# A change to a kernel

A Trainium2 kernel in Tile for eight cores. Each change is traced through the code before it is run; then its result is given, and at the end why.

## The inputs

From the reference program:

~~~python
D_MODEL = 1024
BATCH = 1
SEQ = 512
DEPTH = 2
CONV_CH = D_MODEL // 2
CONV_WIDTH = 31
DIFF_HEADS = 4
DIFF_HEAD_DIM = (D_MODEL // 2) // DIFF_HEADS // 2
DIFF_QK = 2 * DIFF_HEADS * DIFF_HEAD_DIM
DIFF_V = DIFF_HEADS * 2 * DIFF_HEAD_DIM
ROPE_THETA = 500000.0
ROT_DIM = DIFF_HEAD_DIM // 4
GDN_HEADS = 4
GDN_HEAD_DIM = (D_MODEL // 2) // GDN_HEADS
GDN_W = GDN_HEADS * GDN_HEAD_DIM
GDN_CONV = 4
GDN_CHUNK = 64
FOX_HEADS = 4
FOX_HEAD_DIM = (D_MODEL // 2) // FOX_HEADS
FOX_W = FOX_HEADS * FOX_HEAD_DIM
Q_BLOCK = 128
D_FF = ((8 * D_MODEL + 3 * 256 - 1) // (3 * 256)) * 256
EVEN_IN = 2 * CONV_CH + 2 * DIFF_QK + DIFF_V
ODD_IN = 4 * GDN_W + 2 * GDN_HEADS + 3 * FOX_W + FOX_HEADS
MIX_W = CONV_CH + DIFF_V
kernel_name = 'hybrid_conformer_diffattn_gdn_fox'
~~~

The reference program's inputs, by name, type and shape, before any split over the cores:

~~~text
x: bfloat16 [1, 512, 1024]
mix_norm_w: bfloat16 [2, 1024]
ffn_norm_w: bfloat16 [2, 1024]
final_norm_w: bfloat16 [1024]
w_in_even: bfloat16 [1, 1024, 2560]
conv_w: bfloat16 [1, 31, 512]
conv_b: bfloat16 [1, 512]
conv_ln_w: bfloat16 [1, 512]
conv_ln_b: bfloat16 [1, 512]
lambda_q1: bfloat16 [1, 64]
lambda_k1: bfloat16 [1, 64]
lambda_q2: bfloat16 [1, 64]
lambda_k2: bfloat16 [1, 64]
diff_subln_w: bfloat16 [1, 128]
gdn_conv_w: bfloat16 [1, 4, 1536]
w_in_odd: bfloat16 [1, 1024, 3596]
gdn_a_log: bfloat16 [1, 4]
gdn_dt_bias: bfloat16 [1, 4]
gdn_norm_w: bfloat16 [1, 128]
fox_forget_bias: bfloat16 [1, 4]
w_out: bfloat16 [2, 1024, 1024]
w_gate: bfloat16 [2, 1024, 2816]
w_up: bfloat16 [2, 1024, 2816]
w_down: bfloat16 [2, 2816, 1024]
~~~

## The kernel

This version passes the check below. Parts that the changes do not touch are left out, as marked.

~~~python
import numpy as np
import ml_dtypes
from concourse import mybir, bass
AF = mybir.ActivationFunctionType
OP = mybir.AluOpType
BF = mybir.dt.bfloat16
F32 = mybir.dt.float32
X = mybir.AxisListType.X
G8 = [list(range(8))]
ALL = ("core_a", "core_b", "hbm")
def input_shard_spec():
    return {
        "x": (None, ALL, None),
        "w_gate": (None, None, ALL),
        "w_up": (None, None, ALL),
        "w_down": (None, ALL, None),
    }
def _consts():
    p = np.arange(128)
    f = {}
    b = {}
    b["ident"] = np.eye(128)
    b["onesD"] = np.full((128, 128), 1 / 1024)
    b["dup"] = (p[:, None] % 64 == p[None, :] % 64) * 1.0
    b["ones512"] = np.full((128, 128), 1 / 512)
    b["ones128"] = np.full((128, 128), 1 / 128)
    b["cmask"] = np.where(p[None, :] <= p[:, None], 0.0, -1e9)
    sq = np.zeros((128, 64))
    pq = np.zeros((128, 64))
    sk = np.zeros((128, 64))
    pk = np.zeros((128, 64))
    for d in range(64):
        sq[d, d] = 1
        sk[64 + d, d] = 1
    for d in range(8):
        pq[d, d + 8] = 1
        pq[d + 8, d] = 1
        pk[64 + d, d + 8] = 1
        pk[64 + d + 8, d] = 1
    b["selq"], b["permq"], b["selk"], b["permk"] = sq, pq, sk, pk
    b["ropec"] = None
    b["ropes"] = None
    b["ones1"] = np.ones((128, 128))
    lo = p[:, None] > p[None, :]
    m8 = (lo & (p[:, None] // 8 == p[None, :] // 8)) * 1.0
    b["m8"], b["m8t"] = m8, m8.T
    for l in (8, 16, 32):
        m = ((p[:, None] // (2 * l) == p[None, :] // (2 * l)) & (p[:, None] % (2 * l) >= l) & (p[None, :] % (2 * l) < l)) * 1.0
        b["mt%d" % l] = m.T
    same = p[:, None] // 64 == p[None, :] // 64
    f["tri64"] = (same & (p[:, None] <= p[None, :])) * 1.0
    f["blk64"] = same * 1.0
    f["dmask"] = np.where(same & (p[:, None] <= p[None, :]), 0.0, -1e9)
    f["triones"] = np.concatenate([(p[:, None] <= p[None, :]) * 1.0, np.ones((128, 384))], 1)
    f["id2"] = np.eye(128)[:, :2]
    f["ind"] = np.stack([p < 64, p >= 64], 1) * 1.0
    pos = np.arange(512, dtype=np.float32)
    inv = (1.0 / (np.float32(500000.0) ** (np.arange(8, dtype=np.float32) / np.float32(8)))).astype(np.float32)
    ang = (pos[:, None] * inv[None, :]).astype(np.float32)
    C = np.ones((128, 512))
    S = np.zeros((128, 512))
    for half in (0, 64):
        for d in range(8):
            C[half + d] = C[half + 8 + d] = np.cos(ang[:, d])
            S[half + d] = np.sin(ang[:, d])
            S[half + 8 + d] = -np.sin(ang[:, d])
    C[:64] *= 0.125
    S[:64] *= 0.125
    b["ropec"], b["ropes"] = C, S
    return b, f
def kernel(tc, ins, outs):
    nc = tc.nc
    V, A, P, T, SY = nc.vector, nc.scalar, nc.gpsimd, nc.tensor, nc.sync
    out = outs[0]
    pid = nc.partition_id()
    h4 = pid % 4
    hi = pid // 4
    def cat(d, dtype, name):
        offs, o = {}, 0
        for k, v in d.items():
            offs[k] = (o, v.shape[1])
            o += v.shape[1]
        arr = np.ascontiguousarray(np.concatenate(list(d.values()), 1).astype(dtype))
        return offs, arr, o
    bd, fd = _consts()
    boff, barr, bn = cat(bd, ml_dtypes.bfloat16, "cb")
    foff, farr, fn = cat(fd, np.float32, "cf")
    cuts = [0, boff["dup"][0], boff["ropec"][0], boff["ones1"][0], bn]
    cbd = [nc.inline_tensor(np.ascontiguousarray(barr[:, a:b_]), name="cb_tab%d" % i) for i, (a, b_) in enumerate(zip(cuts, cuts[1:]))]
    cf_d = nc.inline_tensor(farr, name="cf_tab")
    fac_d = nc.inline_tensor(np.array([[1, 0], [0, -1]] * 4, np.float32), name="fac_tab")
    with tc.sbuf_pool(name="w", bufs=1) as wp, tc.sbuf_pool(name="s", bufs=1) as sp0, tc.psum_pool(name="ps", bufs=8) as pp:
        pools = [sp0]
        class _Top:
            def tile(self, *a, **k):
                return pools[-1].tile(*a, **k)
        sp = _Top()
        class scratch:
            def __init__(self, name):
                self.g = tc.sbuf_pool(name=name, bufs=1)
            def __enter__(self):
                pools.append(self.g.__enter__())
            def __exit__(self, *e):
                pools.pop()
                return self.g.__exit__(*e)
        def ps(shape=(128, 512), dt=F32):
            return pp.tile(list(shape), dt, tag="p", name="p")
        with tc.manual_schedule(engines={mybir.EngineType.Activation, mybir.EngineType.Pool}):
            xs = sp.tile([64, 1024], BF, name="xs")
            SY.dma_start(out=xs[:], in_=ins["x"][0])
            cbt = [wp.tile([128, b_ - a_], BF, name="cb%d" % i) for i, (a_, b_) in enumerate(zip(cuts, cuts[1:]))]
            A.dma_start(out=cbt[0][:], in_=cbd[0][:, :])
            stg0 = sp.tile([8, 128], BF, name="stg0")
            A.dma_start(out=stg0[:], in_=ins["mix_norm_w"][0].rearrange("(r p) -> r p", p=128))
            stg = sp.tile([96, 128], BF, name="stg")
            V.memset(stg[:], 0.0)
            wev = wp.tile([128, 8, 512], BF, tag="win", name="wev")
            wi = ins["w_in_even"][0].rearrange("(c p) n -> p c n", p=128)
            def ld(dst, base, n):
                SY.dma_start(out=dst, in_=wi[:, :, bass.ds(base, n)])
            ld(wev[:, :, 0:64], pid * 64 + 1024, 64)
            ld(wev[:, :, 64:128], pid * 64 + 1536, 64)
            ld(wev[:, :, 384:512], (pid // 2) * 128 + 2048, 128)
            ld(wev[:, :, 256:320], pid * 64 + 512, 64)
            ld(wev[:, :, 128:192], pid * 64, 64)
            SY.dma_start(out=cbt[1][:], in_=cbd[1][:, :])
            SY.dma_start(out=cbt[2][:], in_=cbd[2][:, :])
            cols = {}
            row = 0
            def vec(name, ap, n):
                nonlocal row
                SY.dma_start(out=stg[row : row + n, :], in_=ap)
                cols[name] = row
                row += n
            r8 = lambda a: a.rearrange("(r p) -> r p", p=128)
            cols.update(cw=64, cvb=80)
            for s in range(2):
                n = 16 - s
                SY.dma_start(out=stg[64 : 64 + n, 64 * s : 64 * s + 64], in_=ins["conv_w"][0, s : s + 2 * n - 1 : 2, bass.ds(pid * 64, 64)])
                SY.dma_start(out=stg[80:81, 64 * s : 64 * s + 64], in_=ins["conv_b"][:, bass.ds(pid * 64, 64)])
            SY.dma_start(out=stg[0:16, :], in_=ins["mix_norm_w"][:, :].rearrange("l (r p) -> (l r) p", p=128))
            SY.dma_start(out=stg[16:32, :], in_=ins["ffn_norm_w"][:, :].rearrange("l (r p) -> (l r) p", p=128))
            cols.update(mix0=0, mix1=8, ffn0=16, ffn1=24)
            row = 32
            vec("fin", r8(ins["final_norm_w"][:]), 8)
            vec("clnw", r8(ins["conv_ln_w"][0]), 4)
            vec("clnb", r8(ins["conv_ln_b"][0]), 4)
            vec("subln", ins["diff_subln_w"][:, :], 1)
            vec("gnorm", ins["gdn_norm_w"][:, :], 1)
            for t in range(3):
                vec("sc%d" % t, ins["gdn_conv_w"][0, :, bass.ds(h4 * 128 + 512 * t, 128)], 4)
            assert row <= 64
            lamv = sp.tile([128, 4, 64], BF, name="lamv")
            facr = sp.tile([128, 2], F32, name="facr")
            hp = sp.tile([128, 3], BF, name="hp")
            cf = wp.tile([128, fn], F32, name="cf")
            def late_loads():
                for i, k in enumerate(["lambda_q1", "lambda_k1", "lambda_q2", "lambda_k2"]):
                    SY.dma_start(out=lamv[:, i, :], in_=ins[k][0].partition_broadcast(128))
                SY.dma_start(out=facr[:], in_=fac_d[bass.ds(pid, 1), :][0].partition_broadcast(128))
                SY.dma_start(out=hp[:, 0:1], in_=ins["gdn_a_log"][0, bass.ds(h4, 1)].partition_broadcast(128))
                SY.dma_start(out=hp[:, 1:2], in_=ins["gdn_dt_bias"][0, bass.ds(h4, 1)].partition_broadcast(128))
                SY.dma_start(out=hp[:, 2:3], in_=ins["fox_forget_bias"][0, bass.ds(h4, 1)].partition_broadcast(128))
            def cB(k):
                o, n = boff[k]
                i = max(j for j in range(4) if cuts[j] <= o)
                return cbt[i][:, o - cuts[i] : o - cuts[i] + n]
            def cF(k):
                o, n = foff[k]
                return cf[:, o : o + n]
            ident = cB("ident")
            wout = [None, None]
            wg = [wp.tile([128, 8, 352], BF, name="wg%d" % l) for l in range(2)]
            wu = [wp.tile([128, 8, 352], BF, name="wu%d" % l) for l in range(2)]
            wd = [wp.tile([128, 3, 1024], BF, name="wd%d" % l) for l in range(2)]
            wsm = wp.tile([128, 8, 2], BF, name="wsm")
            DEP = mybir.DependencyInfo(mybir.DependencyClass.Sync, mybir.DependencyReason.DATA)
            wq = []
            def wload(dst, src):
                d = SY.dma_start(out=dst, in_=src)
                for prev in wq[-2:-1]:
                    tc.add_manual_dep(d.ins, prev.ins.name, DEP, reason="weight stream depth")
                if gate and gate[0] is not None:
                    tc.add_manual_dep(d.ins, gate[0].ins.name, DEP, reason="weight stream gate")
                wq.append(d)
            gate = []
            def load_out(l):
                wout[l] = wp.tile([128, 8, 1024], BF, tag="wout", name="wout%d" % l)
                src = ins["w_out"][l].rearrange("(c p) n -> p c n", p=128)
                for j in range(4):
                    wload(wout[l][:, 2 * j : 2 * j + 2, :], src[:, 2 * j : 2 * j + 2, :])
            def load_ffn(l):
                for j in range(2):
                    c = slice(4 * j, 4 * j + 4)
                    wload(wg[l][:, c, :], ins["w_gate"][l].rearrange("(c p) n -> p c n", p=128)[:, c, :])
                    wload(wu[l][:, c, :], ins["w_up"][l].rearrange("(c p) n -> p c n", p=128)[:, c, :])
                wload(wd[l][:, 0:2, :], ins["w_down"][l, 0:256, :].rearrange("(c p) n -> p c n", p=128))
                wload(wd[l][0:96, 2, :], ins["w_down"][l, 256:352, :])
            vc = wp.tile([128, 96], F32, name="vc")
            A.preload_act_table_set("natural_log_exp_and_others")
            def col(k, i=0):
                c = cols[k] + i
                return vc[:, c : c + 1]
            def colb(k, n, w):
                c = cols[k]
                return vc[:, c : c + n].unsqueeze(2).to_broadcast([128, n, w])
            vc0 = wp.tile([128, 8], F32, name="vc0")
            pst0 = ps((128, 8), BF)
            T.transpose(pst0[:], stg0[:], ident[0:8, 0:8])
            V.tensor_copy(vc0[:], pst0[:])
            ss2 = sp.tile([64, 2], F32, name="ss2")
            st_ = scratch("st")
            st_.__enter__()
            jk = sp.tile([64, 1024], BF, name="jk")
            A.activation(jk[:, 0:512], xs[:, 0:512], AF.Square, accum_out=ss2[:, 0:1])
            V.tensor_tensor(jk[:, 512:1024], xs[:, 512:1024], xs[:, 512:1024], op=OP.mult)
            V.reduce_sum(ss2[:, 1:2], jk[:, 512:1024], axis=X)
            rs0 = sp.tile([64, 1], F32, name="rs0")
            V.tensor_tensor(rs0[:], ss2[:, 0:1], ss2[:, 1:2], op=OP.add)
            A.activation(rs0[:], rs0[:], AF.Ln, bias=1e-6, scale=1.0 / 1024)
            A.activation(rs0[:], rs0[:], AF.Exp, scale=-0.5)
            xh = sp.tile([64, 1024], BF, name="xh")
            V.tensor_scalar(xh[:], xs[:], rs0[:], None, op0=OP.mult)
            h0s = []
            for j in range(2):
                pst = ps((128, 4, 64), BF)
                for c in range(4):
                    T.transpose(pst[:, c, :], xh[:, (4 * j + c) * 128 : (4 * j + c) * 128 + 128], ident[0:64, 0:64])
                hT = sp0.tile([128, 4, 64], BF, tag="hT%d" % j, bufs=2, name="h0T%d" % j)
                V.tensor_tensor(hT[:], pst[:], vc0[:, 4 * j : 4 * j + 4].unsqueeze(2).to_broadcast([128, 4, 64]), op=OP.mult)
                h0s.append(hT)
            st_.__exit__(None, None, None)
            cnt = [0]
            def nm(s):
                cnt[0] += 1
                return "%s_%d" % (s, cnt[0])
            def LE():
                A.preload_act_table_set("natural_log_exp_and_others")
            def SILU():
                A.preload_act_table_set("silu_and_others")
            def rsqrt_to(dst, src, scale, eps, post=0.0):
                A.activation(dst, src, AF.Ln, bias=eps, scale=scale)
                A.activation(dst, dst, AF.Exp, bias=post, scale=-0.5)
            def warm(n, src):
                p = ps()
                for _ in range(n):
                    T.matmul(p[:, 0:256], ident, src, start=True, stop=True)
            def norm(xT, wname, keep=0):
                xw = sp.tile([128, 8, 64], F32, tag="xw", bufs=1, name=nm("xw"))
                sq = sp.tile([128, 8, 64], BF, tag="nsq", bufs=1, name=nm("sq"))
                pss = ps((128, 64))
                for j in range(2):
                    h = slice(4 * j, 4 * j + 4)
                    A.activation(sq[:, h], xT[:, h], AF.Square)
                    for c in range(4 * j, 4 * j + 4):
                        T.matmul(pss[:], cB("onesD"), sq[:, c, :], start=c == 0, stop=c == 7)
                for j in range(2):
                    h = slice(4 * j, 4 * j + 4)
                    c0 = cols[wname] + 4 * j
                    V.tensor_tensor(xw[:, h], xT[:, h], vc[:, c0 : c0 + 4].unsqueeze(2).to_broadcast([128, 4, 64]), op=OP.mult)
                rs = sp.tile([128, 64], F32, tag="nrs", bufs=1, name=nm("rs"))
                rsqrt_to(rs[:], pss[:], 1.0, 1e-6)
                hs = []
                for j in range(2):
                    hT = sp.tile([128, 4, 64], BF, tag="hT%d" % j, bufs=2, name=nm("hT"))
                    V.tensor_tensor(hT[:], xw[:, 4 * j : 4 * j + 4, :], rs[:].unsqueeze(1).to_broadcast([128, 4, 64]), op=OP.mult)
                    hs.append(hT)
                if keep:
                    warm(keep, hs[0][:].rearrange("p c f -> p (c f)"))
                return hs
            def exchange(pairs, mode):
                with tc.collective(replica_groups=G8, shared_outs=[d for d, _ in pairs], sems=len(pairs)) as cc:
                    for (d, s), sem in zip(pairs, cc.sems):
                        inc = cc.remote_dma_broadcast_einops(d, s, remote_sem=sem, **mode)
                        cc.wait_inc(sem, inc, acquire=[d])
            def allgather_h(hs):
                H = [sp.tile([128, 8, 4, 64], BF, tag="H%d" % j, bufs=2, name=nm("H")) for j in range(2)]
                exchange([(H[j][:], hs[j][:]) for j in range(2)], dict(repeat="R p c f -> S p R c f"))
                return H
            def a2a(dst, src):
                exchange([(dst, src)], dict(rearrange="R p S f -> S p R f"))
            def hk(H, c):
                return H[c // 4][:, :, c % 4, :]
            def natural(pv, name):
                vT = sp.tile([128, 512], BF, name=name + "T")
                A.copy(vT[:], pv[:])
                pt = ps((128, 4, 128), BF)
                for t in range(4):
                    T.transpose(pt[:, t, :], vT[:, 128 * t : 128 * t + 128], ident)
                v = sp.tile([128, 4, 128], BF, name=name)
                V.tensor_copy(v[:], pt[:])
                return v
            def softmax_tile(src, width, fac_ap, pfx):
                nmx = sp.tile([128, 1], F32, tag=pfx + "nm", bufs=4, name="nm")
                V.reduce_max(nmx[:], src, axis=X, negate=True)
                pe = sp.tile([128, 512], BF, tag=pfx + "pe", bufs=3, name="pe")
                sm = sp.tile([128, 1], F32, tag=pfx + "sm", bufs=4, name="sm")
                A.activation(pe[:, 0:width], src, AF.Exp, bias=nmx[:], accum_out=sm[:])
                rc = sp.tile([128, 1], F32, tag=pfx + "rc", bufs=4, name="rc")
                V.reciprocal(rc[:], sm[:])
                if fac_ap is not None:
                    V.tensor_tensor(rc[:], rc[:], fac_ap, op=OP.mult)
                pn = sp.tile([128, 512], BF, tag=pfx + "pn", bufs=4, name="pn")
                V.tensor_scalar(pn[:, 0:width], pe[:, 0:width], rc[:], None, op0=OP.mult)
                return pn
            def pv_tile(t, pn, vs, po, dst, pfx):
                w = 128 * (t + 1)
                ppt = ps((128, 512), BF)
                for kb in range(t + 1):
                    T.transpose(ppt[:, kb * 128 : kb * 128 + 128], pn[:, kb * 128 : kb * 128 + 128], ident)
                pt = sp.tile([128, 512], BF, tag=pfx + "pt", bufs=2, name="pt")
                V.tensor_copy(pt[:, 0:w], ppt[:, 0:w])
                for kb in range(t + 1):
                    T.matmul(po[:, t * 128 : t * 128 + 128], vs[:, kb, :], pt[:, kb * 128 : kb * 128 + 128], start=kb == 0, stop=kb == t)
                A.copy(dst, po[:, t * 128 : t * 128 + 128])
            warm(16, h0s[0][:].rearrange("p c f -> p (c f)"))
            H = allgather_h(h0s)
            xT = sp.tile([128, 8, 64], F32, name="xT0")
            pst = ps((128, 8, 64), BF)
            for c in range(8):
                T.transpose(pst[:, c, :], xs[:, c * 128 : c * 128 + 128], ident[0:64, 0:64])
            V.tensor_copy(xT[:], pst[:])
            V.tensor_copy(wev[:, :, 320:384], wev[:, :, 256:320])
            V.tensor_copy(wev[:, :, 192:256], wev[:, :, 128:192])
            late_loads()
            yT = sp.tile([128, 8, 64], BF, name="yT0")
            last = [None]
            def proj(H, w, lo, n=128):
                p = ps((n, 512))
                for c in range(8):
                    last[0] = T.matmul(p[:], w[:, c, lo : lo + n], hk(H, c), start=c == 0, stop=c == 7)
                return p
            with scratch("m0"):
# ... lines 334 to 338 left out
                t1 = sp.tile([128, 512], BF, name="t1")
                t2 = sp.tile([128, 512], BF, name="t2")
                V.tensor_tensor(t1[:], pqk[:], cB("ropec"), op=OP.mult)
                V.tensor_tensor(t2[:], pqk[:], cB("ropes"), op=OP.mult)
                pgat = proj(H, wev, 256)
                lp = sp.tile([128, 2, 64], F32, name="lp")
                V.tensor_tensor(lp[:], lamv[:, 0::2, :], lamv[:, 1::2, :], op=OP.mult)
                ls = sp.tile([128, 2], F32, name="ls")
                V.reduce_sum(ls[:], lp[:], axis=X)
                le = sp.tile([128, 2], F32, name="le")
                A.activation(le[:], ls[:], AF.Exp)
                lam = sp.tile([128, 1], F32, name="lam")
                V.tensor_tensor(lam[:], le[:, 0:1], le[:, 1:2], op=OP.subtract)
                fac = sp.tile([128, 1], F32, name="fac")
                V.tensor_scalar(fac[:], lam[:], 0.2, facr[:, 1:2], op0=OP.add, op1=OP.mult)
                V.tensor_tensor(fac[:], fac[:], facr[:, 0:1], op=OP.add)
                sg = sp.tile([128, 512], F32, name="sg")
                A.activation(sg[:], pgat[:], AF.Tanh, scale=0.5)
                pval = proj(H, wev, 128)
                qk = []
                for n_, k_ in enumerate(("q", "k")):
                    pr = ps((64, 512))
                    T.matmul(pr[:], cB("sel" + k_), t1[:], start=True, stop=False)
                    T.matmul(pr[:], cB("perm" + k_), t2[:], start=False, stop=True)
                    r = sp.tile([64, 512], BF, name="rope%d" % n_)
                    A.copy(r[:], pr[:])
                    qk.append(r)
                LE()
                pst = ps((128, 96), BF)
                T.transpose(pst[:], stg[:], ident[0:96, 0:96])
                V.tensor_copy(vc[:], pst[:])
                subw = wp.tile([128, 1], F32, name="subw")
                V.tensor_scalar(subw[:], col("subln"), 0.8, None, op0=OP.mult)
                cdg = wp.tile([128, 16, 128], BF, name="cdg")
                for i in range(16):
                    V.tensor_scalar(cdg[:, i, :], cB("dup"), col("cw", i), 0.5, op0=OP.mult, op1=OP.mult)
                U = sp.tile([128, 544], BF, name="U")
                P.memset(U[:, 0:32], 0.0)
                P.memset(U[64:128, 541:544], 0.0)
                P.memset(U[0:64, 542:544], 0.0)
                V.scalar_tensor_tensor(U[0:64, 30:542], sg[0:64], 1.0, pval[0:64], op0=OP.add, op1=OP.mult)
                V.scalar_tensor_tensor(U[64:128, 29:541], sg[64:128], 1.0, pval[64:128], op0=OP.add, op1=OP.mult)
                pSs = []
                for t in range(4):
                    w = 128 * (t + 1)
                    pS = ps()
                    T.matmul(pS[:, 0:w], qk[0][:, t * 128 : t * 128 + 128], qk[1][:, 0:w], start=True, stop=False)
                    T.matmul(pS[:, w - 128 : w], ident, cB("cmask"), start=False, stop=True)
                    pSs.append(pS)
                pc = ps()
                def conv_mm(i0, i1):
                    for i in range(i0, i1):
                        T.matmul(pc[:], cdg[:, i, :], U[:, 2 * i : 2 * i + 512], start=i == 0, stop=i == 15)
                pns = [softmax_tile(pSs[t][:, 0 : 128 * (t + 1)], 128 * (t + 1), fac[:], "d") for t in range(4)]
                pts = []
                def ptrans(t):
                    w = 128 * (t + 1)
                    ppt = ps((128, 512), BF)
                    for kb in range(t + 1):
                        T.transpose(ppt[:, kb * 128 : kb * 128 + 128], pns[t][:, kb * 128 : kb * 128 + 128], ident)
                    pt = sp.tile([128, 512], BF, name="dpt%d" % t)
                    V.tensor_copy(pt[:, 0:w], ppt[:, 0:w])
                    pts.append(pt)
                conv_mm(0, 16)
                cs = sp.tile([128, 8, 64], BF, name="cs")
                A.activation(cs[:], pc[:].rearrange("p (s f) -> p s f", s=8), AF.Identity, bias=col("cvb"))
                cr = sp.tile([128, 8, 64], BF, name="cr")
                a2a(cr[:], cs[:])
                pv = proj(H, wev, 384)
                vT = sp.tile([128, 512], BF, name="vT")
                A.copy(vT[:], pv[:])
                for t in range(4):
                    ptrans(t)
                pvt = ps((128, 4, 128), BF)
                for t in range(4):
                    T.transpose(pvt[:, t, :], vT[:, 128 * t : 128 * t + 128], ident)
                vs = sp.tile([128, 4, 128], BF, name="vs")
                V.tensor_copy(vs[:], pvt[:])
                ds_ = sp.tile([128, 8, 64], BF, name="ds")
                po = ps((128, 8, 64))
                for t in range(4):
                    for kb in range(t + 1):
                        T.matmul(po[:, 2 * t : 2 * t + 2], vs[:, kb, :], pts[t][:, kb * 128 : kb * 128 + 128], start=kb == 0, stop=kb == t)
                A.copy(ds_[:, 0:4], po[:, 0:4])
                V.tensor_copy(ds_[:, 4:8], po[:, 4:8])
                dr = sp.tile([128, 8, 64], BF, name="dr")
                a2a(dr[:], ds_[:])
                warm(10, ds_[:, 0:4, :].rearrange("p c f -> p (c f)"))
                pm = ps((128, 64))
                for r in range(8):
                    T.matmul(pm[:], cB("onesD"), cr[:, r, :], start=r == 0, stop=r == 7)
                xc = sp.tile([128, 4, 64], F32, name="xc")
                for s in range(2):
                    q_ = slice(64 * s, 64 * s + 64)
                    V.tensor_tensor(xc[q_], cr[q_, s::2, :], pm[q_].unsqueeze(1).to_broadcast([64, 4, 64]), op=OP.subtract)
                sqc = sp.tile([128, 4, 64], BF, name="sqc")
                A.activation(sqc[:], xc[:], AF.Square)
                pvr = ps((128, 64))
                for r in range(4):
                    T.matmul(pvr[:], cB("ones512"), sqc[:, r, :], start=r == 0, stop=r == 3)
                rsc = sp.tile([128, 64], F32, name="rsc")
                rsqrt_to(rsc[:], pvr[:], 1.0, 1e-5)
                V.tensor_tensor(xc[:], xc[:], colb("clnw", 4, 64), op=OP.mult)
                V.tensor_tensor(xc[:], xc[:], rsc[:].unsqueeze(1).to_broadcast([128, 4, 64]), op=OP.mult)
                V.tensor_tensor(xc[:], xc[:], colb("clnb", 4, 64), op=OP.add)
                sgc = sp.tile([128, 4, 64], F32, name="sgc")
                V.tensor_scalar(sgc[:], xc[:], -1.0, 40.0, op0=OP.mult, op1=OP.min)
                A.activation(sgc[:], sgc[:], AF.Exp)
                A.activation(sgc[:], sgc[:], AF.Ln, bias=1.0)
                A.activation(sgc[:], sgc[:], AF.Exp, scale=-1.0)
                V.tensor_tensor(yT[:, 0:4, :], xc[:], sgc[:], op=OP.mult)
                yd = sp.tile([128, 4, 64], F32, name="yd")
                V.tensor_tensor(yd[:], dr[:, 0::2, :], dr[:, 1::2, :], op=OP.add)
                sqd = sp.tile([128, 4, 64], BF, name="sqd")
                A.activation(sqd[:], yd[:], AF.Square)
                pd = ps((128, 4, 64))
                T.matmul(pd[:], cB("ones128"), sqd[:], start=True, stop=True)
                rsd = sp.tile([128, 4, 64], F32, name="rsd")
                rsqrt_to(rsd[:], pd[:], 1.0, 1e-6)
                V.scalar_tensor_tensor(yT[:, 4:8, :], yd[:], subw[:], rsd[:], op0=OP.mult, op1=OP.mult)
            def out_proj(l, yT, xT):
                p = [ps((128, 4, 64)) for _ in range(2)]
                def mm(kc, j):
                    for f_ in range(4):
                        fc = 4 * j + f_
                        T.matmul(p[j][:, f_, :], wout[l][:, kc, fc * 128 : fc * 128 + 128], yT[:, kc, :],
                                 start=(kc == 0 and f_ == 0), stop=(kc == 7), skip_group_check=True)
# ... lines 466 to 468 left out
                xn = sp.tile([128, 8, 64], F32, tag="xn", bufs=2, name=nm("xn"))
                for j in range(2):
                    for kc in range(4, 8):
                        mm(kc, j)
                    V.tensor_tensor(xn[:, 4 * j : 4 * j + 4], p[j][:], xT[:, 4 * j : 4 * j + 4], op=OP.add)
                return xn
            wod_ = []
            sdg = wp.tile([128, 12, 128], BF, name="sdg")
            def build_sdg():
                for i in range(12):
                    P.tensor_scalar(sdg[:, i, :], ident, col("sc%d" % (i // 4), i % 4), None, op0=OP.mult)
            def load_odd():
                SY.dma_start(out=cbt[3][:], in_=cbd[3][:, :])
                SY.dma_start(out=cf[:], in_=cf_d[:, :])
                wod = wp.tile([128, 8, 512], BF, tag="win", name="wod")
                wio = ins["w_in_odd"][0].rearrange("(c p) n -> p c n", p=128)
                for j in range(3):
                    wload(wod[:, :, 128 * j : 128 * j + 128], wio[:, :, bass.ds(h4 * 128 + hi * 2056 + 512 * j, 128)])
                wload(wod[:, :, 384:512], wio[:, :, bass.ds(h4 * 128 + 1536, 128)])
                wload(wsm[:, :, 0:1], wio[:, :, bass.ds(h4 + hi * 1544 + 2048, 1)])
                wload(wsm[:, :, 1:2], wio[:, :, bass.ds(h4 + 2052, 1)])
                load_out(1)
                wod_.append(wod)
            def ffn(l, xT):
                H = allgather_h(norm(xT, "ffn%d" % l, 16))
# ... lines 494 to 507 left out
                for i in range(3):
                    g = sp.tile([128, 512], F32, tag="gs", bufs=2, name="g")
                    A.activation(g[0 : fw[i]], pg[i][:], AF.Silu)
                    a = sp.tile([128, 512], BF, tag="act%d" % i, bufs=2, name="a")
# ... lines 512 to 514 left out
                xn = sp.tile([128, 8, 64], F32, tag="xn", bufs=2, name=nm("xn"))
                rrs = [sp.tile([128, 8, 4, 64], BF, tag="rr%d" % j, bufs=1, name=nm("rr")) for j in range(2)]
                with tc.collective(replica_groups=G8, shared_outs=[r[:] for r in rrs], sems=2) as cc:
                    for j in range(2):
                        sd = sp.tile([128, 8, 4, 64], BF, tag="sd", bufs=2, name=nm("sd"))
# ... lines 520 to 531 left out
                for j in range(2):
                    p = ps((128, 4, 64))
                    for r in range(8):
                        T.matmul(p[:], ident, rrs[j][:, r], start=r == 0, stop=r == 7)
                    V.tensor_tensor(xn[:, 4 * j : 4 * j + 4, :], p[:], xT[:, 4 * j : 4 * j + 4, :], op=OP.add)
                return xn
            xT = out_proj(0, yT, xT)
            xT = ffn(0, xT)
            H = allgather_h(norm(xT, "mix1", 16))
            ms = sp.tile([128, 8, 64], BF, name="ms")
            load_ffn(1)
            wod = wod_[0]
            def small(H, n):
                p0 = ps((n, 512))
                for c in range(8):
                    T.matmul(p0[:], wsm[:, c, 0:n], hk(H, c), start=c == 0, stop=c == 7)
                s_ = sp.tile([n, 512], F32, name="smT%d" % n)
                V.tensor_copy(s_[:], p0[:])
                p = ps((128, 4, n))
                for t in range(4):
                    T.transpose(p[:, t, :], s_[:, 128 * t : 128 * t + 128], cF("id2")[0:n, 0:n])
                return p
            def logsig(x, n, nmx):
                mn = sp.tile([128, n], F32, name=nmx + "mn")
                ab = sp.tile([128, n], F32, name=nmx + "ab")
                V.tensor_scalar(mn[:], x, 0.0, None, op0=OP.min)
                V.scalar_tensor_tensor(ab[:], mn[:], 2.0, x, op0=OP.mult, op1=OP.subtract)
                A.activation(ab[:], ab[:], AF.Exp)
                A.activation(ab[:], ab[:], AF.Ln, bias=1.0)
                V.tensor_tensor(mn[:], mn[:], ab[:], op=OP.subtract)
                return mn
            def gdn():
                sl = lambda t: slice(128 * t, 128 * t + 128)
                psm = small(H, 2)
                x2 = sp.tile([128, 8], F32, name="x2")
                V.tensor_copy(x2[:, 0:4], psm[:, :, 0])
                V.tensor_scalar(x2[:, 4:8], psm[:, :, 1], hp[:, 1:2], -1.0, op0=OP.add, op1=OP.mult)
                l2 = logsig(x2[:], 8, "g")
                be = sp.tile([128, 4], F32, name="be")
                A.activation(be[:], l2[:, 0:4], AF.Exp)
                nbe = sp.tile([128, 4], F32, name="nbe")
                V.tensor_scalar(nbe[:], be[:], -1.0, None, op0=OP.mult)
                ea = sp.tile([128, 1], F32, name="ea")
                A.activation(ea[:], hp[:, 0:1], AF.Exp)
                g = sp.tile([128, 4], F32, name="g")
# ... lines 577 to 584 left out
                gc = sp.tile([128, 4], F32, name="gc")
                V.tensor_copy(gc[:], pgc[:])
                ngc = sp.tile([128, 4], F32, name="ngc")
                V.tensor_scalar(ngc[:], pgc[:], -1.0, None, op0=OP.mult)
                kd1 = sp.tile([128, 4], F32, name="kd1")
                V.tensor_tensor(kd1[:], pgl[:], gc[:], op=OP.subtract)
                A.activation(kd1[:], kd1[:], AF.Exp)
                kdm = sp.tile([128, 4, 2], F32, name="kdm")
                V.tensor_tensor(kdm[:], kd1[:].unsqueeze(2).to_broadcast([128, 4, 2]), cF("ind").unsqueeze(1).to_broadcast([128, 4, 2]), op=OP.mult)
                eg = sp.tile([128, 4], F32, name="eg")
                A.activation(eg[:], gc[:], AF.Exp)
                egl = sp.tile([128, 4, 2], F32, name="egl")
# ... lines 597 to 600 left out
                Gm = sp.tile([128, 4, 128], F32, name="Gm")
                V.tensor_tensor(Gm[:], pG[:], cF("dmask").unsqueeze(1).to_broadcast([128, 4, 128]), op=OP.add)
                dT = sp.tile([128, 4, 128], BF, name="dT")
                for t in range(4):
                    A.activation(dT[:, t, :], Gm[:, t, :], AF.Exp, bias=ngc[:, t : t + 1])
                egr = sp.tile([128, 512], BF, name="egr")
# ... lines 607 to 609 left out
                for j in range(3):
                    r = sp.tile([128, 515], BF, name="graw%d" % j)
# ... lines 612 to 616 left out
                for j in range(3):
# ... lines 618 to 620 left out
                    s_ = sp.tile([128, 512], BF, name="gs%d" % j)
# ... lines 622 to 624 left out
                zs = sp.tile([128, 512], BF, name="zs")
# ... lines 626 to 629 left out
                for j in range(2):
                    sq = sp.tile([128, 512], BF, name="gsq%d" % j)
# ... lines 632 to 634 left out
                    rn = sp.tile([128, 512], F32, name="grn%d" % j)
                    A.activation(rn[:], p[:], AF.Ln, bias=1e-6)
                    rb = sp.tile([128, 512], BF, name="grb%d" % j)
                    A.activation(rb[:], rn[:], AF.Exp, scale=-0.5, bias=(-0.5 * float(np.log(128.0)) if j == 0 else 0.0))
                    n_ = sp.tile([128, 512], BF, name="gn%d" % j)
# ... lines 640 to 648 left out
                bT = sp.tile([128, 4, 128], BF, name="bT")
                for t in range(4):
                    V.scalar_tensor_tensor(bT[:, t, :], pKK[:, t, :], nbe[:, t : t + 1], dT[:, t, :], op0=OP.mult, op1=OP.mult)
                qkm = sp.tile([128, 4, 128], BF, name="qkm")
                V.tensor_tensor(qkm[:], pQK[:], dT[:], op=OP.mult)
                def b4(a):
                    return a.unsqueeze(1).to_broadcast([128, 4, 128])
                n0T = sp.tile([128, 4, 128], BF, name="n0T")
                V.tensor_tensor(n0T[:], bT[:], b4(cB("m8t")), op=OP.mult)
                btl = {}
                for l in (8, 16, 32):
                    btl[l] = sp.tile([128, 4, 128], BF, name="bt%d" % l)
                    P.tensor_tensor(btl[l][:], bT[:], b4(cB("mt%d" % l)), op=OP.mult)
                def mm4(terms):
                    p = ps((128, 4, 128))
                    for t in range(4):
                        for i, (l_, r_) in enumerate(terms):
                            T.matmul(p[:, t, :], ident if l_ is None else l_[:, t, :], r_[:, t, :], start=i == 0, stop=i == len(terms) - 1)
                    return p
                ev = [0]
                def cp(p, name):
                    s_ = sp.tile([128, 4, 128], BF, name=name)
                    ev[0] += 1
                    if ev[0] % 2:
                        V.tensor_copy(s_[:], p[:])
                    else:
                        A.copy(s_[:], p[:])
                    return s_
# ... lines 677 to 680 left out
                t2_ = sp.tile([128, 4, 128], BF, name="t2m")
                V.tensor_tensor(t2_[:], n0[:], b4(ident), op=OP.add)
                t2T = sp.tile([128, 4, 128], BF, name="t2mT")
# ... lines 684 to 704 left out
                vk = sp.tile([128, 4, 2, 128], BF, name="vk")
                A.copy(vk[:, :, 0, :], ptv[:])
                V.tensor_tensor(vk[:, :, 1, :], ptk[:], eg[:].unsqueeze(2).to_broadcast([128, 4, 128]), op=OP.mult)
                kd = sp.tile([128, 4, 2, 128], BF, name="kd")
                for s in range(2):
                    V.tensor_tensor(kd[:, :, s, :], ptk[:], kdm[:, :, s : s + 1].to_broadcast([128, 4, 128]), op=OP.mult)
                uw = sp.tile([128, 4, 2, 128], BF, name="uw")
# ... lines 712 to 717 left out
                mneg = sp.tile([128, 8, 128], BF, name="mneg")
# ... lines 719 to 724 left out
                qe = sp.tile([128, 512], BF, name="qe")
                P.tensor_tensor(qe[:], qn[:], egr[:], op=OP.mult)
                pqh = mm4([(uw[:, :, 1, :], qkm)])
                qh = sp.tile([128, 512], BF, name="qh")
# ... lines 729 to 732 left out
                for n in range(8):
                    t, s = n // 2, n % 2
                    if n < 7:
# ... lines 736 to 739 left out
                        nS = sp.tile([128, 128], F32, name="S32_%d" % n)
                        nb = sp.tile([128, 128], BF, name="Sb_%d" % n)
# ... lines 742 to 753 left out
                    if s == 1:
                        sq = sp.tile([128, 128], BF, name="osq%d" % t)
# ... lines 756 to 758 left out
                        rs = sp.tile([128, 128], F32, name="ors%d" % t)
                        rsqrt_to(rs[:], pr[:], 1.0, 1e-6)
                        og = sp.tile([128, 128], F32, name="og%d" % t)
                        V.tensor_tensor(og[:], po[:, t, :], rs[:], op=OP.mult)
                        V.tensor_tensor(ms[:, 2 * t : 2 * t + 2, :].rearrange("p s f -> p (s f)"), og[:], zs[:, sl(t)], op=OP.mult)
            def fox():
# ... lines 765 to 768 left out
                q = sp.tile([128, 512], BF, name="fq")
                k = sp.tile([128, 512], BF, name="fk")
# ... lines 771 to 773 left out
                x1 = sp.tile([128, 4], F32, name="fx1")
# ... lines 775 to 780 left out
                cn = sp.tile([128, 512], F32, name="cn")
                V.tensor_copy(cn[:], pcn[:])
                po = ps()
                for t in range(4):
# ... lines 785 to 788 left out
                    ss = sp.tile([128, 512], F32, tag="fss", bufs=2, name="ss")
# ... lines 790 to 798 left out
            yT = sp.tile([128, 8, 64], BF, name="yT1")
# ... lines 800 to 802 left out
            xw = sp.tile([128, 8, 64], BF, tag="xw16", name="xwf")
            sq = sp.tile([128, 8, 64], BF, tag="nsq", bufs=1, name="sqf")
# ... lines 805 to 814 left out
            rsf = sp.tile([64, 1], F32, name="rsf")
            rsqrt_to(rsf[:], pss[:], 1.0, 1e-6)
            fr = [wp.tile([64, 8, 512], BF, tag="wout" if j == 0 else "win", name="fr%d" % j) for j in range(2)]
            fo = [sp.tile([64, 512], BF, name="fo%d" % j) for j in range(2)]
# ... lines 819 to 824 left out
~~~

## The check

Each version is built for the chip and then run in the instruction-level simulator with its race detector on. The run must end, and the outputs must be finite and agree with the reference within bounds. A version can fail by a data race, a semaphore race, a deadlock, NaN or inf, wrong values, a read of memory that it has not written, or a refusal by the build. The simulator fills memory that was never written with NaN and refuses most reads of bytes that still belong to an earlier tile. Tile gives a tile its slot at its first write; tiles of one tag take their slots in the order in which the code first writes them, while other ready work may be reordered; a deadlock over slots is found when the kernel is built. The race detector takes semaphore waits and drains, with what follows from them, as order. Queue order serves between TensorE's matmuls and transposes, except in the row-tile case below; on another engine it does not order a compute instruction's write after an earlier compute instruction's read, whatever the distance. It also counts as data races, when nothing orders them, two engines on one PSUM bank and 32-partition quadrant, reads included; two matmuls from different row tiles of one tiling mode into one bank and quadrant; and two Pool instructions in which different Q7 cores both read or both write the same 16 partitions, the cores being counted from each operand's start partition. A wait on an engine's compute instruction covers its earlier compute instructions. Most reads of SBUF or PSUM bytes last written under another tensor's name are refused, padding included.

## Change 1, to the kernel above

~~~diff
--- before.py
+++ after.py
@@ -85,7 +85,7 @@
     bd, fd = _consts()
     boff, barr, bn = cat(bd, ml_dtypes.bfloat16, "cb")
     foff, farr, fn = cat(fd, np.float32, "cf")
-    cuts = [0, boff["dup"][0], boff["ropec"][0], boff["ones1"][0], bn]
+    cuts = [0, boff["ones512"][0], boff["ropec"][0], boff["ones1"][0], bn]
     cbd = [nc.inline_tensor(np.ascontiguousarray(barr[:, a:b_]), name="cb_tab%d" % i) for i, (a, b_) in enumerate(zip(cuts, cuts[1:]))]
     cf_d = nc.inline_tensor(farr, name="cf_tab")
     fac_d = nc.inline_tensor(np.array([[1, 0], [0, -1]] * 4, np.float32), name="fac_tab")
@@ -112,8 +112,13 @@
             A.dma_start(out=cbt[0][:], in_=cbd[0][:, :])
             stg0 = sp.tile([8, 128], BF, name="stg0")
             A.dma_start(out=stg0[:], in_=ins["mix_norm_w"][0].rearrange("(r p) -> r p", p=128))
-            stg = sp.tile([96, 128], BF, name="stg")
-            V.memset(stg[:], 0.0)
+            stgc = sp.tile([17, 128], BF, name="stgc")
+            V.memset(stgc[:], 0.0)
+            for s in range(2):
+                n = 16 - s
+                A.dma_start(out=stgc[0:n, 64 * s : 64 * s + 64], in_=ins["conv_w"][0, s : s + 2 * n - 1 : 2, bass.ds(pid * 64, 64)])
+                A.dma_start(out=stgc[16:17, 64 * s : 64 * s + 64], in_=ins["conv_b"][:, bass.ds(pid * 64, 64)])
+            stg = sp.tile([64, 128], BF, name="stg")
             wev = wp.tile([128, 8, 512], BF, tag="win", name="wev")
             wi = ins["w_in_even"][0].rearrange("(c p) n -> p c n", p=128)
             def ld(dst, base, n):
@@ -125,6 +130,17 @@
             ld(wev[:, :, 128:192], pid * 64, 64)
             SY.dma_start(out=cbt[1][:], in_=cbd[1][:, :])
             SY.dma_start(out=cbt[2][:], in_=cbd[2][:, :])
+            lamv = sp.tile([128, 4, 64], BF, name="lamv")
+            facr = sp.tile([128, 2], F32, name="facr")
+            hp = sp.tile([128, 3], BF, name="hp")
+            cf = wp.tile([128, fn], F32, name="cf")
+            def late_loads():
+                for i, k in enumerate(["lambda_q1", "lambda_k1", "lambda_q2", "lambda_k2"]):
+                    SY.dma_start(out=lamv[:, i, :], in_=ins[k][0].partition_broadcast(128))
+                SY.dma_start(out=facr[:], in_=fac_d[bass.ds(pid, 1), :][0].partition_broadcast(128))
+                SY.dma_start(out=hp[:, 0:1], in_=ins["gdn_a_log"][0, bass.ds(h4, 1)].partition_broadcast(128))
+                SY.dma_start(out=hp[:, 1:2], in_=ins["gdn_dt_bias"][0, bass.ds(h4, 1)].partition_broadcast(128))
+                SY.dma_start(out=hp[:, 2:3], in_=ins["fox_forget_bias"][0, bass.ds(h4, 1)].partition_broadcast(128))
             cols = {}
             row = 0
             def vec(name, ap, n):
@@ -133,11 +149,7 @@
                 cols[name] = row
                 row += n
             r8 = lambda a: a.rearrange("(r p) -> r p", p=128)
-            cols.update(cw=64, cvb=80)
-            for s in range(2):
-                n = 16 - s
-                SY.dma_start(out=stg[64 : 64 + n, 64 * s : 64 * s + 64], in_=ins["conv_w"][0, s : s + 2 * n - 1 : 2, bass.ds(pid * 64, 64)])
-                SY.dma_start(out=stg[80:81, 64 * s : 64 * s + 64], in_=ins["conv_b"][:, bass.ds(pid * 64, 64)])
+            late_loads()
             SY.dma_start(out=stg[0:16, :], in_=ins["mix_norm_w"][:, :].rearrange("l (r p) -> (l r) p", p=128))
             SY.dma_start(out=stg[16:32, :], in_=ins["ffn_norm_w"][:, :].rearrange("l (r p) -> (l r) p", p=128))
             cols.update(mix0=0, mix1=8, ffn0=16, ffn1=24)
@@ -150,17 +162,6 @@
             for t in range(3):
                 vec("sc%d" % t, ins["gdn_conv_w"][0, :, bass.ds(h4 * 128 + 512 * t, 128)], 4)
             assert row <= 64
-            lamv = sp.tile([128, 4, 64], BF, name="lamv")
-            facr = sp.tile([128, 2], F32, name="facr")
-            hp = sp.tile([128, 3], BF, name="hp")
-            cf = wp.tile([128, fn], F32, name="cf")
-            def late_loads():
-                for i, k in enumerate(["lambda_q1", "lambda_k1", "lambda_q2", "lambda_k2"]):
-                    SY.dma_start(out=lamv[:, i, :], in_=ins[k][0].partition_broadcast(128))
-                SY.dma_start(out=facr[:], in_=fac_d[bass.ds(pid, 1), :][0].partition_broadcast(128))
-                SY.dma_start(out=hp[:, 0:1], in_=ins["gdn_a_log"][0, bass.ds(h4, 1)].partition_broadcast(128))
-                SY.dma_start(out=hp[:, 1:2], in_=ins["gdn_dt_bias"][0, bass.ds(h4, 1)].partition_broadcast(128))
-                SY.dma_start(out=hp[:, 2:3], in_=ins["fox_forget_bias"][0, bass.ds(h4, 1)].partition_broadcast(128))
             def cB(k):
                 o, n = boff[k]
                 i = max(j for j in range(4) if cuts[j] <= o)
@@ -196,7 +197,7 @@
                     wload(wu[l][:, c, :], ins["w_up"][l].rearrange("(c p) n -> p c n", p=128)[:, c, :])
                 wload(wd[l][:, 0:2, :], ins["w_down"][l, 0:256, :].rearrange("(c p) n -> p c n", p=128))
                 wload(wd[l][0:96, 2, :], ins["w_down"][l, 256:352, :])
-            vc = wp.tile([128, 96], F32, name="vc")
+            vc = wp.tile([128, 64], F32, name="vc")
             A.preload_act_table_set("natural_log_exp_and_others")
             def col(k, i=0):
                 c = cols[k] + i
@@ -208,6 +209,7 @@
             pst0 = ps((128, 8), BF)
             T.transpose(pst0[:], stg0[:], ident[0:8, 0:8])
             V.tensor_copy(vc0[:], pst0[:])
+            vcc = wp.tile([128, 17], F32, name="vcc")
             ss2 = sp.tile([64, 2], F32, name="ss2")
             st_ = scratch("st")
             st_.__enter__()
@@ -313,6 +315,12 @@
                 for kb in range(t + 1):
                     T.matmul(po[:, t * 128 : t * 128 + 128], vs[:, kb, :], pt[:, kb * 128 : kb * 128 + 128], start=kb == 0, stop=kb == t)
                 A.copy(dst, po[:, t * 128 : t * 128 + 128])
+            pst = ps((128, 17), BF)
+            T.transpose(pst[:], stgc[:], ident[0:17, 0:17])
+            V.tensor_copy(vcc[:], pst[:])
+            cdg = wp.tile([128, 16, 128], BF, name="cdg")
+            for i in range(16):
+                V.tensor_scalar(cdg[:, i, :], cB("dup"), vcc[:, i : i + 1], 0.5, op0=OP.mult, op1=OP.mult)
             warm(16, h0s[0][:].rearrange("p c f -> p (c f)"))
             H = allgather_h(h0s)
             xT = sp.tile([128, 8, 64], F32, name="xT0")
@@ -322,7 +330,6 @@
             V.tensor_copy(xT[:], pst[:])
             V.tensor_copy(wev[:, :, 320:384], wev[:, :, 256:320])
             V.tensor_copy(wev[:, :, 192:256], wev[:, :, 128:192])
-            late_loads()
             yT = sp.tile([128, 8, 64], BF, name="yT0")
             last = [None]
             def proj(H, w, lo, n=128):
@@ -341,17 +348,6 @@
                 V.tensor_tensor(t1[:], pqk[:], cB("ropec"), op=OP.mult)
                 V.tensor_tensor(t2[:], pqk[:], cB("ropes"), op=OP.mult)
                 pgat = proj(H, wev, 256)
-                lp = sp.tile([128, 2, 64], F32, name="lp")
-                V.tensor_tensor(lp[:], lamv[:, 0::2, :], lamv[:, 1::2, :], op=OP.mult)
-                ls = sp.tile([128, 2], F32, name="ls")
-                V.reduce_sum(ls[:], lp[:], axis=X)
-                le = sp.tile([128, 2], F32, name="le")
-                A.activation(le[:], ls[:], AF.Exp)
-                lam = sp.tile([128, 1], F32, name="lam")
-                V.tensor_tensor(lam[:], le[:, 0:1], le[:, 1:2], op=OP.subtract)
-                fac = sp.tile([128, 1], F32, name="fac")
-                V.tensor_scalar(fac[:], lam[:], 0.2, facr[:, 1:2], op0=OP.add, op1=OP.mult)
-                V.tensor_tensor(fac[:], fac[:], facr[:, 0:1], op=OP.add)
                 sg = sp.tile([128, 512], F32, name="sg")
                 A.activation(sg[:], pgat[:], AF.Tanh, scale=0.5)
                 pval = proj(H, wev, 128)
@@ -364,20 +360,23 @@
                     A.copy(r[:], pr[:])
                     qk.append(r)
                 LE()
-                pst = ps((128, 96), BF)
-                T.transpose(pst[:], stg[:], ident[0:96, 0:96])
-                V.tensor_copy(vc[:], pst[:])
-                subw = wp.tile([128, 1], F32, name="subw")
-                V.tensor_scalar(subw[:], col("subln"), 0.8, None, op0=OP.mult)
-                cdg = wp.tile([128, 16, 128], BF, name="cdg")
-                for i in range(16):
-                    V.tensor_scalar(cdg[:, i, :], cB("dup"), col("cw", i), 0.5, op0=OP.mult, op1=OP.mult)
                 U = sp.tile([128, 544], BF, name="U")
                 P.memset(U[:, 0:32], 0.0)
                 P.memset(U[64:128, 541:544], 0.0)
                 P.memset(U[0:64, 542:544], 0.0)
                 V.scalar_tensor_tensor(U[0:64, 30:542], sg[0:64], 1.0, pval[0:64], op0=OP.add, op1=OP.mult)
                 V.scalar_tensor_tensor(U[64:128, 29:541], sg[64:128], 1.0, pval[64:128], op0=OP.add, op1=OP.mult)
+                lp = sp.tile([128, 2, 64], F32, name="lp")
+                V.tensor_tensor(lp[:], lamv[:, 0::2, :], lamv[:, 1::2, :], op=OP.mult)
+                ls = sp.tile([128, 2], F32, name="ls")
+                V.reduce_sum(ls[:], lp[:], axis=X)
+                le = sp.tile([128, 2], F32, name="le")
+                A.activation(le[:], ls[:], AF.Exp)
+                lam = sp.tile([128, 1], F32, name="lam")
+                V.tensor_tensor(lam[:], le[:, 0:1], le[:, 1:2], op=OP.subtract)
+                fac = sp.tile([128, 1], F32, name="fac")
+                V.tensor_scalar(fac[:], lam[:], 0.2, facr[:, 1:2], op0=OP.add, op1=OP.mult)
+                V.tensor_tensor(fac[:], fac[:], facr[:, 0:1], op=OP.add)
                 pSs = []
                 for t in range(4):
                     w = 128 * (t + 1)
@@ -401,29 +400,19 @@
                     pts.append(pt)
                 conv_mm(0, 16)
                 cs = sp.tile([128, 8, 64], BF, name="cs")
-                A.activation(cs[:], pc[:].rearrange("p (s f) -> p s f", s=8), AF.Identity, bias=col("cvb"))
+                A.activation(cs[:], pc[:].rearrange("p (s f) -> p s f", s=8), AF.Identity, bias=vcc[:, 16:17])
                 cr = sp.tile([128, 8, 64], BF, name="cr")
                 a2a(cr[:], cs[:])
+                pst = ps((128, 64), BF)
+                T.transpose(pst[:], stg[:], ident[0:64, 0:64])
+                V.tensor_copy(vc[:], pst[:])
+                subw = wp.tile([128, 1], F32, name="subw")
+                V.tensor_scalar(subw[:], col("subln"), 0.8, None, op0=OP.mult)
                 pv = proj(H, wev, 384)
                 vT = sp.tile([128, 512], BF, name="vT")
                 A.copy(vT[:], pv[:])
                 for t in range(4):
                     ptrans(t)
-                pvt = ps((128, 4, 128), BF)
-                for t in range(4):
-                    T.transpose(pvt[:, t, :], vT[:, 128 * t : 128 * t + 128], ident)
-                vs = sp.tile([128, 4, 128], BF, name="vs")
-                V.tensor_copy(vs[:], pvt[:])
-                ds_ = sp.tile([128, 8, 64], BF, name="ds")
-                po = ps((128, 8, 64))
-                for t in range(4):
-                    for kb in range(t + 1):
-                        T.matmul(po[:, 2 * t : 2 * t + 2], vs[:, kb, :], pts[t][:, kb * 128 : kb * 128 + 128], start=kb == 0, stop=kb == t)
-                A.copy(ds_[:, 0:4], po[:, 0:4])
-                V.tensor_copy(ds_[:, 4:8], po[:, 4:8])
-                dr = sp.tile([128, 8, 64], BF, name="dr")
-                a2a(dr[:], ds_[:])
-                warm(10, ds_[:, 0:4, :].rearrange("p c f -> p (c f)"))
                 pm = ps((128, 64))
                 for r in range(8):
                     T.matmul(pm[:], cB("onesD"), cr[:, r, :], start=r == 0, stop=r == 7)
@@ -436,6 +425,20 @@
                 pvr = ps((128, 64))
                 for r in range(4):
                     T.matmul(pvr[:], cB("ones512"), sqc[:, r, :], start=r == 0, stop=r == 3)
+                pvt = ps((128, 4, 128), BF)
+                for t in range(4):
+                    T.transpose(pvt[:, t, :], vT[:, 128 * t : 128 * t + 128], ident)
+                vs = sp.tile([128, 4, 128], BF, name="vs")
+                V.tensor_copy(vs[:], pvt[:])
+                ds_ = sp.tile([128, 8, 64], BF, name="ds")
+                po = ps((128, 8, 64))
+                for t in range(4):
+                    for kb in range(t + 1):
+                        T.matmul(po[:, 2 * t : 2 * t + 2], vs[:, kb, :], pts[t][:, kb * 128 : kb * 128 + 128], start=kb == 0, stop=kb == t)
+                A.copy(ds_[:, 0:4], po[:, 0:4])
+                V.tensor_copy(ds_[:, 4:8], po[:, 4:8])
+                dr = sp.tile([128, 8, 64], BF, name="dr")
+                a2a(dr[:], ds_[:])
                 rsc = sp.tile([128, 64], F32, name="rsc")
                 rsqrt_to(rsc[:], pvr[:], 1.0, 1e-5)
                 V.tensor_tensor(xc[:], xc[:], colb("clnw", 4, 64), op=OP.mult)
~~~

### Trace

1. Hunks in order.
 - `cuts[1]` moves from the offset of `dup` to that of `ones512`, so `dup` moves from `cbt[1]` to `cbt[0]`.
 - A new `stgc` [17,128] BF gets a memset and four Activation-queue DMAs. `stg` shrinks to [64,128] and its `V.memset(stg[:], 0.0)` goes.
 - `lamv`, `facr`, `hp`, `cf` and `late_loads` are defined earlier. The call comes before the `stg` row loads.
 - The conv loads into `stg` and the `cw`/`cvb` entries of `cols` go.
 - `vc` becomes [128,64], and a new `vcc` [128,17] F32 appears.
 - A transpose of `stgc` into a [128,17] BF PSUM tile, the copy to `vcc` and the building of `cdg` come before the first allgather.
 - The lambda block moves after `U`.
 - The `stg` transpose, `vc` and `subw` move after `a2a(cr[:], cs[:])`, with shape 64.
 - The bias becomes `vcc[:, 16:17]`.
 - The V-transpose, `po`, `ds_` and `dr` block moves after `pvr`, and `warm(10, ...)` goes.

2. Constants. The column order is ident 0..127, onesD 128..255, dup 256..383, ones512 from 384. `cuts` is therefore [0, 384, ropec, ones1, bn]. `cB("dup")` has o = 256, and the largest j with `cuts[j] <= 256` is 0, giving `cbt[0][:, 256:384]`, which the Activation DMA fills. `cB("ones512")` has o = 384, hence j = 1 and local offset 0. No constant straddles a cut, so lookups stay right.

3. `stgc` contents. For s = 0, n = 16: rows 0..15, columns 0..63 take `conv_w[0, 0:31:2]`, which is 16 rows. For s = 1, n = 15: rows 0..14, columns 64..127 take `conv_w[0, 1:30:2]`, which is rows 1,3,..,29, so 15 rows. Row 15, columns 64..127 keeps the memset zero. Row 16 gets `conv_b` in both halves. All 17 rows are written, since the memset covers them. The DMAs overlap the memset, and Tile tracks that write-after-write and puts a wait on it.

4. Is the 17-wide transpose harmful? Its output is 2-byte, and the Trainium skill's PSUM page says an odd count zeroes the half-word after the last element. That half-word is the 18th slot of a row. A PSUM tile is padded to a bank, and `V.tensor_copy(vcc[:], pst[:])` reads only 17. Element 16 starts an aligned word, so it lands at its own address. `ident[0:17, 0:17]` matches K = 17. This closes.

5. `cdg` and the bias. `cdg[:, i, :]` for i = 0, 7, 15 reads `vcc[:, 0]`, `vcc[:, 7]`, `vcc[:, 15]`, the former `cw` columns, as F32 pointer scalars. The bias column 16 is the former `cvb`. `cdg` is complete before `conv_mm(0, 16)` through the tracked dependency. Values are unchanged.

6. `stg` contents, now without a memset. Who writes its 64 rows? `stg[0:16, :]` takes mix_norm_w (2 × 8 rows). `stg[16:32, :]` takes ffn_norm_w. Then `row = 32`: `fin` 8 rows gives 40, `clnw` 4 gives 44, `clnb` 4 gives 48, `subln` 1 gives 49, `gnorm` 1 gives 50. The loop `for t in range(3)` adds 4 each: 54, 58, 62. `assert row <= 64` holds with 62, and the assert does not require equality. The last DMA writes rows 58..61, so rows 62 and 63 have no DMA writer.

7. Does another line write rows 62 and 63? The old `V.memset(stg[:], 0.0)` covered all 96 rows, these two included. The diff replaces it by `V.memset(stgc[:], 0.0)`, a different tile. The removed conv loads wrote rows 64..80 only. No printed line writes `stg[62:64]`. The tile sits in the top pool from the start, so no earlier tile of that pool is shown to have left data under it. It is memory never written.

8. Is it read? `T.transpose(pst[:], stg[:], ident[0:64, 0:64])` takes all 64 partitions as operand. So 2 rows × 128 elements × 2 bytes are read unwritten, on every schedule and every core. Does it matter that columns 62 and 63 of `vc` have no user? `cols` tops out at `sc2` = 58 with i up to 3, so column 61 is the last one used. The read happens all the same. If the transpose is evaluated as `in.T @ identity`, as the Trainium skill's TensorE page gives it, NaN × 0 in the contraction spreads to all 64 columns. If it moves bits only, columns 62 and 63 of `pst` still carry NaN into `V.tensor_copy(vc[:], pst[:])`. Either way the simulator meets unwritten bytes at this transpose.

9. Moved lambda block: `lamv` and `facr` are loaded by `late_loads()` earlier than before, and `fac` is still made before `softmax_tile(..., fac[:], "d")` uses it. The `AF.Exp` now follows `LE()`, whose set holds exp. This closes.

10. Moved second exchange: `pm` needs `cr`, which needs only the other cores' `cs`, sent before in code order on every core. `ds_` copies on Activation now follow the Square of `xc`, which depends on `cr` and not on `dr`. There is no cycle. At this point `pvr`, `pvt` and `po` are open, `pm` has its last reader in the `xc` subtraction, and the four score tiles are done, so eight PSUM slots suffice.

11. Early reads of `vc`: `subw`, `clnw` and `clnb` are all used after the new place of the copy. The caller of `build_sdg` is in lines left out and is not guessed at.

12. Space: `stgc` adds 256 bytes and `vcc` 68, while `vc` loses 128 per partition, so growth is small. `bass.ds(pid * 64, 64)` on the Activation queue is new for this code; the Trainium skill does not say anything against it.

13. Ranking. The one certain fault is the transpose of 64 rows of `stg` of which 62 are written, independent of schedule. It is met before `vc` feeds anything. The same event could be reported as NaN, since the fill is NaN, but the cause is a read of never-written memory. The forecast is that failure, with NaN as the nearest alternative.

Verdict before the run: it reads memory that it has not written, or goes out of bounds (chance of passing: 4 in 100).

### Result

The version produced NaN or inf.

~~~text
concourse.bass_interp.WorkerFailure: Worker process crashed during simulation: 1 (exit code 1), 2 (exit code 1), 3 (exit code 1), 4 (exit code 1), 5 (exit code 1), 6 (exit code 1), 7 (exit code 1), 8 (exit code 1)
Worker 1 raised bass_rust.NonfiniteError: p_413 has 256 nan elements, 3.125%
(The other workers' errors are in this exception's `raised`, and on stderr.)
~~~

## Trying a fix

Steps 6 to 8 found this fault. 256 NaN elements are 3.125% of 8192, the size of the [128, 64] tile `pst`: two columns of 128, from rows 62 and 63 of `stg`. The repair tried here initialises those rows, so the dropped `stg` memset returns.

~~~diff
--- before.py
+++ after.py
@@ -120,4 +120,5 @@
                 A.dma_start(out=stgc[16:17, 64 * s : 64 * s + 64], in_=ins["conv_b"][:, bass.ds(pid * 64, 64)])
             stg = sp.tile([64, 128], BF, name="stg")
+            V.memset(stg[:], 0.0)
             wev = wp.tile([128, 8, 512], BF, tag="win", name="wev")
             wi = ins["w_in_even"][0].rearrange("(c p) n -> p c n", p=128)
~~~

The memset covers all 64 rows before the row loads, which Tile orders after it, so the transpose reads only written bytes and columns 62 and 63 of `vc` become zero. It adds no tile and no PSUM slot. The remaining risk is a fault that the NaN stop hid later, in the moved exchange of `dr` or in left-out lines; the build already succeeded, which weighs against a slot deadlock. Chance of passing: 88 in 100.

The patched version passed the check.

The run confirms that writing all 64 rows of `stg` before the transpose ends the failure, and it shows no second fault; the patched version was not run on a chip. The patch cures the fault. It gives up one part of the change: the row loads into `stg` wait again for a VectorE memset. Writing the two rows is not the only repair: cutting the transpose, its output and the copy to the 62 loaded rows is another place to mend.

## Why change 1 failed

The rule is that every row that this transpose reads must have been written if the copy then reads the column of `pst` made from it; the check counts a read of memory that the version has not written as a failure and fills such memory with NaN. Before the change, `V.memset(stg[:], 0.0)` covered all 96 rows, those without a load included.

No printed `cols` entry reaches column 62 or 63. On a chip leftover bytes in those two unused columns would harm nothing if its transpose keeps the columns apart, as the simulator's did here (not run on a chip).

The trace in hindsight. Steps 6 to 8 decided it, and the right transpose was blamed. The event was reported as NaN in a PSUM tile, which step 13 put second as "the nearest alternative"; its first choice, a refused read of never-written memory, is not what the simulator reported.

The failing run settles step 8's open doubt for the simulator: the NaN stayed in two columns and did not spread over all 64. Step 11 left the caller of `build_sdg` to unseen lines. Step 10 named no second fault, and the patched version passed with that order.

To carry over. When a change removes a memset and resizes a staging tile, add up the rows the remaining DMAs write and compare with the rows the transpose reads; an assert with `<=` does not make them equal.
